# A change to a kernel

A Trainium2 kernel in raw Bass. Each change is traced through the code before it is run; then its result is given, and at the end why.

## The inputs

From the reference program:

~~~python
D_MODEL = 1024
BATCH = 1
SEQ = 128
DEPTH = 1
DEC_BATCH = 1
DEC_SEQ = 128
PAST_LEN = 128
GRID_W = 64
D_S5 = 768
S5_H = 16
N_S5_GROUPS = D_S5 // S5_H
S5_STATE = 64
D_FNET = D_MODEL - D_S5
N_FNET_GROUPS = 4
FNET_GW = D_FNET // N_FNET_GROUPS
N_EXPERTS = 32
TOP_K = 4
D_FF = D_MODEL
SWIGLU_LIMIT = 7.0
SWIGLU_ALPHA = 1.702
RMS_EPS = 1e-6
DT_MIN = 1e-3
DT_MAX = 1e-1
POS_TEMP = 10000.0
kernel_name = 'hymba_s5_fnet_moe_diffusion_step'
_drawn_inputs = setup_inputs
def setup_inputs(seed: int = 0) -> dict:
    key = jax.random.key(seed)
    ks = jax.random.split(key, 32)
    f32 = jnp.float32
    def nrm(k, shape, scale):
        return scale * jax.random.normal(k, shape, f32)
    G, P, H, E, D = N_S5_GROUPS, S5_STATE, S5_H, N_EXPERTS, D_MODEL
    lam_im = jnp.broadcast_to(jnp.pi * jnp.arange(P, dtype=f32), (DEPTH, 2, G, P)) + nrm(ks[7], (DEPTH, 2, G, P), 0.01)
    return {
        'x_prompt': nrm(ks[0], (BATCH, SEQ, D), 1.0),
        'x_sample': nrm(ks[1], (DEC_BATCH, DEC_SEQ, D), 1.0),
        'c': nrm(ks[2], (DEC_BATCH, D), 1.0),
        'state_s5_re': nrm(ks[3], (DEC_BATCH, DEPTH, 2, G, P), 0.3),
        'state_s5_im': nrm(ks[4], (DEC_BATCH, DEPTH, 2, G, P), 0.3),
        'c_ctx': nrm(ks[5], (D,), 1.0),
        'w_ada': nrm(ks[6], (DEPTH, D, 6 * D), D ** -0.5),
        'b_ada': nrm(ks[8], (DEPTH, 6 * D), 0.01),
        'norm1_g': 1.0 + nrm(ks[9], (DEPTH, D), 0.02),
        'w_in': nrm(ks[10], (DEPTH, D, D), D ** -0.5),
        's5_lam_re': -0.5 + nrm(ks[11], (DEPTH, 2, G, P), 0.01),
        's5_lam_im': lam_im,
        's5_log_dt': jax.random.uniform(ks[12], (DEPTH, 2, G), f32, math.log(DT_MIN), math.log(DT_MAX)),
        's5_b_re': nrm(ks[13], (DEPTH, 2, G, P, H), (2 * H) ** -0.5),
        's5_b_im': nrm(ks[14], (DEPTH, 2, G, P, H), (2 * H) ** -0.5),
        's5_c_re': nrm(ks[15], (DEPTH, 2, G, H, P), (2 * P) ** -0.5),
        's5_c_im': nrm(ks[16], (DEPTH, 2, G, H, P), (2 * P) ** -0.5),
        's5_d': nrm(ks[17], (DEPTH, D_S5), 1.0),
        's5_w_glu': nrm(ks[18], (DEPTH, D_S5, D_S5), D_S5 ** -0.5),
        'w_fnet': nrm(ks[19], (DEPTH, N_FNET_GROUPS, FNET_GW, FNET_GW), FNET_GW ** -0.5),
        'w_out': nrm(ks[20], (DEPTH, D, D), D ** -0.5),
        'norm2_g': 1.0 + nrm(ks[21], (DEPTH, D), 0.02),
        'w_router': nrm(ks[22], (DEPTH, D, E), D ** -0.5),
        'b_router': nrm(ks[23], (DEPTH, E), 0.01),
        'w_gate': nrm(ks[24], (DEPTH, E, D, D_FF), D ** -0.5),
        'b_gate': nrm(ks[25], (DEPTH, E, D_FF), 0.01),
        'w_up': nrm(ks[26], (DEPTH, E, D, D_FF), D ** -0.5),
        'b_up': nrm(ks[27], (DEPTH, E, D_FF), 0.01),
        'w_down': nrm(ks[28], (DEPTH, E, D_FF, D), D_FF ** -0.5),
        'b_down': nrm(ks[29], (DEPTH, E, D), 0.01),
        'norm_f_g': 1.0 + nrm(ks[30], (D,), 0.02),
    }
def setup_inputs(seed=0):
    import zlib
    import numpy as np
    out = dict(_drawn_inputs(seed))
    spreads = {}
    factors = {'s5_lam_re': 3.835,
     'b_router': 3.139,
     'b_gate': 8.0,
     'b_up': 8.0,
     'b_down': 8.0,
     'norm_f_g': 2.764}
    for name, (base, spread) in spreads.items():
        noise = np.random.default_rng([zlib.crc32(name.encode()), seed]).standard_normal(out[name].shape)
        drawn = base * np.exp(spread * noise) if base else spread * noise
        out[name] = __import__('jax').numpy.asarray(drawn.astype(out[name].dtype))
    for name, factor in factors.items():
        out[name] = (out[name] * factor).astype(out[name].dtype)
    return out
~~~

## The kernel

This version passes the check below. Parts that the changes do not touch are left out, as marked.

~~~python
import math
from contextlib import ExitStack
import numpy as np
import concourse.bass as bass
from concourse import mybir
F32 = mybir.dt.float32
BF16 = mybir.dt.bfloat16
I32 = mybir.dt.int32
ALU = mybir.AluOpType
ACT = mybir.ActivationFunctionType
AX = mybir.AxisListType
P = 128
D = 1024
# ... lines 14 to 22 left out
NCT = DS5 // P
TC = 2 * NC
NE = 32
SL_ = 32
NR = NE + 4 * 2 * L // SL_
NRT = NR + 1
HALF = 512
QU = D // 4
MODW = 256
EPS = 1e-6
# ... lines 33 to 37 left out
NSLOT = 12
# ... lines 39 to 45 left out
CW = _w
# ... lines 47 to 60 left out
    tt = CH * (r % NC) + r // NC
# ... lines 62 to 92 left out
def laid_out(x):
# ... lines 94 to 107 left out
    w_ada = x['w_ada'][0].reshape(2, 4, P, 6, D).transpose(3, 0, 2, 1, 4).reshape(6, 2, P, 4 * D)
    w_glu = channel_rows(channel_rows(x['s5_w_glu'][0]).T).T
    w_out = np.concatenate([channel_rows(x['w_out'][0][:DS5]), x['w_out'][0][DS5:]])
    biases = np.concatenate([x['b_gate'][0], x['b_up'][0], x['b_down'][0]], axis=1)
    down = x['w_down'].reshape(1, NE, 4, P, 2, D).transpose(0, 1, 3, 2, 4, 5).reshape(1, NE, D, D)
    return [("constants", constant_tile(x['w_fnet'])), ("positions", position_table()),
            ("tokens", token_rows(x['x_prompt'][0], x['x_sample'][0])), ("params", params), ("b", bt), ("c", ct),
            ("rows", rows), ("skip", skip.reshape(2, HS, NP * HS)), ("w_ada", w_ada), ("w_in5", by_partition(x['w_in'][0][:, :DS5], KD)),
            ("w_inf", by_partition(x['w_in'][0][:, DS5:], KD)),
# ... lines 117 to 123 stand in the diff
    with ctx:
        BASE = 128 + SCRATCH
        SLOT = 4 * D * 4
        RING = BASE
        A_OFF = RING + 3 * SLOT
# ... lines 129 to 133 left out
        X_OFF = RING + 11 * SLOT
        HT_OFF = X_OFF + 8192
        F_OFF = RING + NSLOT * SLOT
        def at(name, off, shape, dt=F32):
            n = int(np.prod(shape[1:])) * (2 if dt == BF16 else 4)
            assert off + n <= 229344, name
            return nc.alloc_sbuf_tensor_at(name, shape, dt, offset=off)
        ring = [at(f"ring{i}", RING + i * SLOT, [P, 4, D]) for i in range(NSLOT)]
        HOME = (((9, 10), (5, 6), (3, 4)), ((7, 8), (1, 2), (11, 0)))
# ... lines 143 to 156 left out
        zT = at("zT", A_OFF, [P, NCT, 256])
# ... lines 158 to 169 left out
        x_tok = at("x_tok", X_OFF, [P, 2, D])
# ... lines 171 to 184 left out
        CO = F_OFF + 8192 + 6144
        cst = at("cst", CO, [P, CW])
        CB = CO + _C["triu"][0] * 4
        otmp = at("otmp", CO + _C["ccbd"][0] * 4, [P, HALF])
        selT = at("selT", CB, [P, 2 * P])
# ... lines 190 to 194 left out
        MD = CO + CW * 4
        mod = at("mod", MD, [P, 6 * MODW])
# ... lines 197 to 201 left out
        ys = at("ys", MD + 4096, [P, QU])
# ... lines 203 to 207 left out
        GA = MD + 6 * MODW * 4
# ... lines 209 to 217 left out
        comb = at("comb", GA + 1600, [P, 2, NE])
        r1c = at("r1c", GA + 1856, [P, 8])
        cnt = at("cnt", GA + 1888, [NE, 8])
        cmp = at("cmp", GA + 1920, [NE, 68])
        tbl = at("tbl", GA + 2208, [1, 168], I32)
        brt_f = at("brt_f", GA + 3008, [1, 68])
        full_rounds = at("full_rounds", GA + 3296, [NE, 8])
        rsm = at("rsm", GA + 3328, [P, 2, 2])
# ... lines 226 to 243 stand in the diff
                S[name] = ctx.enter_context(nc.semaphore(name))
            return S[name]
        N_T = 10
# ... lines 247 to 253 stand in the diff
            first[n_] = len(bank_of)
            for i_ in range(k_ if isinstance(k_, int) else len(k_)):
                b_ = len(bank_of) % NB if isinstance(k_, int) else k_[i_]
                bank_of.append(b_)
                turn_of.append(uses[b_])
                uses[b_] += 1
        bank_full = sem("bank_full")
        bank_drained = [sem(f"bank_drained{b}") for b in range(8)]
        def bank(stage, i=0):
            return ps[:, bank_of[first[stage] + i], :]
        def claim(pe, stage, i=0):
            n = first[stage] + i
            if turn_of[n]:
                pe.wait_ge(bank_drained[bank_of[n]], turn_of[n])
            return bank(stage, i)
        def filled(eng, stage, i=0):
            eng.wait_ge(bank_full, first[stage] + i + 1)
            return bank(stage, i)
        def drained(ins, stage, i=0):
            ins.then_inc(bank_drained[bank_of[first[stage] + i]], 1)
        def emptied(eng, stage, i=0):
# ... lines 275 to 280 stand in the diff
        EARLY = (((1, 0), 0), ((1, 1), 1), ((0, 0), 2), ((0, 1), SPARE), ((2, 0), 2), ((2, 1), 0), ((3, 0), 2), ((3, 1), 0),
                 ((4, 0), 2), ((4, 1), 1), ((5, 0), 0), ((5, 1), 2))
        early_home, early_turn, seen = {}, {}, [0] * 4
# ... lines 284 to 294 left out
        def mod_bank(j):
            b, col = ((5, 0), (7, 0), (6, 0), (6, 1), (7, 0), (5, 0))[j]
            return ps[:, b, col * MODW:(col + 1) * MODW]
        block = ctx.enter_context(nc.Block())
        def tok_rows(j, s):
            b = (j % 2) * 64 + s * 32
            return slice(b, b + 32), j // 2
        def store_tokens(eng, j):
            for s, t in ((0, y_prompt), (1, y_sample)):
                rows, tau = tok_rows(j, s)
# ... lines 305 to 310 stand in the diff
            a, b = HOME[turn][m]
            return b != a + 1
        def tile_of(turn, m, k):
            a, b = HOME[turn][m]
            return (ring[a] if k < 4 else ring[b])[:, k % 4] if apart(turn, m) else pairs[a][:, k]
# ... lines 316 to 326 left out
        def _(sp):
            def load(dst, src, s):
                sp.dma_start(dst, src).then_inc(sem(s), 16)
            def early(unit):
                h, turn = early_home[unit], early_turn[unit]
                if turn:
                    sp.wait_ge(early_used[h], turn)
# ... lines 334 to 381 left out
            load(wout[:, :, :].rearrange("p k c -> p (k c)"), w_out, "wout_in")
            def prefetch(e, m):
                load_matrix(W3[m][0, e], e, m)
            def load_matrix(w, turn, m):
                a, b = HOME[turn][m]
                sp.dma_start(pairs[a][:, :, :].rearrange("p k c -> p (k c)"), whole(w)).then_inc(unit_in[turn][m], 16)
# ... lines 388 to 398 stand in the diff
                load(rb[32 * b:32 * b + 32, :, :].rearrange("p n d -> p (n d)"),
                     mods_dram[b % 2:b % 2 + 1, 0:3, :].rearrange("s j d -> s (j d)").broadcast_to([32, 3 * D]), "rb_in")
            sp.wait_ge(bank_full, first["y"] + 3)
            prefetch(0, 0)
            sp.wait_ge(sem("bias_ready"), 1)
            sp.wait_ge(bank_full, first["zT"] + 3)
            prefetch(0, 1)
# ... lines 406 to 418 stand in the diff
            load_half(w_down[0, 1], 1, 1)
# ... lines 420 to 426 stand in the diff
                    for m in range(2):
                        sp.wait_ge(unit_used[m], done)
                        load_matrix(W3[m][0, bass.ds(e, 1)].rearrange("e f c -> (e f) c"), turn, m)
                    down = w_down[0, bass.ds(e, 1)].rearrange("e f c -> (e f) c")
                    if turn == 0:
                        sp.wait_ge(unit_used[3], done)
                        load_matrix(down, turn, 2)
                    else:
# ... lines 435 to 446 stand in the diff
            sp.wait_ge(sem("y_out"), 16 * 8)
        def loc_out(copy, b, i, d):
            kb, r, g2 = i // 4, i // 2 % 2, i % 2
            at0, rows = g2 * G + 16 * kb, slice(64 * d, 64 * d + 64)
            chunks = b[rows].rearrange("p (c x) -> p c x", x=16)
            return copy(SL[rows, 1:NC + 1, r, at0:at0 + 16], chunks[:, ::-1, :] if d else chunks)
        def uc_out(copy, b, tau, n, jj):
            return copy(uc[:, 24 * n:24 * n + 24, 2 * tau + jj, :],
# ... lines 455 to 458 left out
        def one_stream(a, s):
            return a.rearrange("p (a s c) -> p a s c", s=2, c=NC)[:, :, s, :]
# ... lines 461 to 466 left out
        def _(pool):
            pool.memset(mod[:, :], 0.0).then_inc(sem("cleared"), 1)
# ... lines 469 to 483 left out
            pool.wait_ge(sem("mod_sums"), 3)
# ... lines 485 to 487 left out
            for s in range(2):
                pool.tensor_tensor(wrs[:, :, s, :], wrt[:, :, :], modT2[:, 1, :, s].unsqueeze(2).broadcast_to([P, KD, NE]),
                                   ALU.mult).then_inc(sem("wrs_ready"), 1)
            pool.wait_ge(sem("rb_in"), 16 * 4)
            for tau in range(2):
                pool.wait_ge(sem("x2_ready"), 2 * tau + 2)
                if tau:
                    pool.wait_ge(sem("h2_ready"), 2)
                pool.tensor_tensor(h_mid[:, :], x_tok[:, tau, :], rb[:, 2, :], ALU.mult).then_inc(sem("hg_ready"), 1)
# ... lines 497 to 504 left out
        def _(pe):
            ident = C("ident")
# ... lines 507 to 509 left out
            def full(ins):
                ins.then_inc(bank_full, 1)
            def mod_half(j, b_):
                out = mod_bank(j)
                w = early_wait(pe, (j, b_))
                for k in range(4):
                    kk = 4 * b_ + k
                    for q in range(4):
                        ins = pe.matmul(out[32 * q:32 * q + 32, :], cs[:, 2 * kk:2 * kk + 32],
                                        w[:, k, q * MODW:(q + 1) * MODW], start=(kk == 0), stop=(kk == 7 and j < 2),
                                        skip_group_check=True)
                ins.then_inc(early_used[early_home[j, b_]], 1)
                if b_ == 0:
                    return
                if j < 2:
                    pe.wait_ge(early_used[early_home[j, b_]], early_turn[j, b_] + 1)
# ... lines 526 to 594 left out
            pe.wait_ge(bank_drained[6], 1)
# ... lines 596 to 679 left out
            pe.wait_ge(sem("mod_sums"), 3)
            pe.wait_ge(sem("gs2_ready"), 1)
            turn_rows(ps[:, 7, 0:256], 3)
            turn_rows(ps[:, 7, 256:512], 4).then_inc(sem("mT_full"), 1)
# ... lines 684 to 693 left out
            pe.matmul(ps[0:2, 6, 0:NE], C("ones", slice(0, 1))[:, 0:2], brt[:, :], start=False, stop=True,
                      skip_group_check=True).then_inc(sem("lgr_full"), 1)
            pe.wait_ge(sem("wglu_in"), 16)
            pe.wait_ge(sem("zT_ready"), 3)
            for i in range(3):
                b = claim(pe, "glu", i)
                for t in range(2):
                    ct = 2 * i + t
                    for k in range(NCT):
                        ins = pe.matmul(b[:, t * 256:(t + 1) * 256], wglu[:, k, ct * P:(ct + 1) * P], zT[:, k, :],
                                        start=(k == 0), stop=(k == NCT - 1))
                full(ins)
                if i == 1:
# ... lines 707 to 712 stand in the diff
                for k in ks:
                    ins = pe.matmul(b, ycT[:, k, tau * P:(tau + 1) * P], wout[:, k, dh * HALF:(dh + 1) * HALF],
                                    start=(k == first_k), stop=(k == last_k), skip_group_check=True)
                return ins
            def turn_x2(b, tau, i):
                for n in range(4):
                    kt = 4 * i + n
                    ins = tr(b[:, n * P:(n + 1) * P], x_tok[:, tau, kt * P:(kt + 1) * P])
# ... lines 721 to 734 left out
            pe.wait_ge(sem("mod_sums"), 4)
            pe.wait_ge(sem("lgc_ready"), 1)
            pe.wait_ge(sem("x2_ready"), 2)
# ... lines 738 to 741 left out
            pe.wait_ge(sem("wrs_ready"), 2)
# ... lines 743 to 747 left out
            pe.wait_ge(sem("x2_ready"), 3)
            turn_x2(claim(pe, "xT1"), 1, 0)
            full(project_out(o3, 1, 1, range(6, 8), None, KD - 1))
            pe.wait_ge(sem("xT_ready"), 3)
            b = claim(pe, "lg1")
            logits(b, 1, 0)
            pe.wait_ge(sem("x2_ready"), 4)
# ... lines 755 to 760 stand in the diff
                    for dq in range(4):
                        ins = pe.matmul(pX[32 * dq:32 * dq + 32, :], sel[:, tau, :],
                                        h2[:, tau, dq * QU:(dq + 1) * QU], start=(tau == 0), stop=(tau == 1),
                                        skip_group_check=True)
# ... lines 765 to 784 left out
            b = claim(pe, "tb")
            pe.matmul(b[0:1, 0:NRT], C("ones", slice(0, NE))[:, 0:1], cmp[:, 0:NRT], start=True, stop=True)
            pe.matmul(b[0:1, NRT:2 * NRT], cnt[:, 1:2], cmp[:, 0:NRT], start=True, stop=True)
            pe.matmul(b[0:1, 2 * NRT + NE:2 * NRT + NE + 1], cnt[:, 1:2], C("ones", slice(0, NE))[:, 0:1], start=True, stop=True)
            full(pe.matmul(b[0:1, 2 * NRT:2 * NRT + NE], cnt[:, 1:2], C("triu", slice(0, NE))[:, 0:NE],
                           start=True, stop=True))
            turn_x(0)
            pe.wait_ge(sem("tables"), 1)
# ... lines 793 to 811 stand in the diff
                    for k in range(KD):
                        if k == 0:
                            pe.wait_ge(unit_in[turn][m], 16 * pair + 16)
                        for fq in range(4):
                            ins = pe.matmul(out[32 * fq:32 * fq + 32, :], XT[:, k % 2, (k // 2) * 32:(k // 2) * 32 + 32],
                                            tile_of(turn, m, k)[:, fq * QU:(fq + 1) * QU], start=False,
                                            stop=(k == KD - 1), skip_group_check=True)
                    ins.then_inc(unit_used[m], 1)
                    if m == 0:
                        gather(R + 1)
                scatter(R - 1)
                for dq in range(4):
                    ins = pe.matmul(pY[32 * dq:32 * dq + 32, :], selb[:, :], bias3[:, 2, dq * QU:(dq + 1) * QU],
                                    start=True, stop=False, skip_group_check=True)
                ins.then_inc(sem("selb_free"), 1)
                pe.wait_ge(sem("act_ready"), R + 1)
                for n in range(2):
                    ins = tr(pA[:, n * P:(n + 1) * P], acts[:, n::2])
                ins.then_inc(sem("act_turned"), 1)
                turn_x(R + 1)
                pe.wait_ge(sem("selw_ready"), R + 1)
                for tau in range(2):
                    ins = tr(pS[:, tau * P:(tau + 1) * P], selw[:, tau, :, :].rearrange("p a b -> p (a b)"))
# ... lines 835 to 841 stand in the diff
                                        tile_of(turn, 2, k)[:, dq * QU:(dq + 1) * QU], start=False, stop=(k == KD - 1),
                                        skip_group_check=True)
                    if k % 4 == 3:
                        ins.then_inc(unit_used[2 + k // 4], 1)
# ... lines 846 to 859 stand in the diff
            def copy_signal(dst, src, stage, i, s):
                drained(act.copy(dst, src), stage, i)
                emptied(act, stage, i)
# ... lines 863 to 871 left out
            act.copy(P4[0:64, :, :, :], Ap[0:64, :, 3::-1, :]).then_inc(sem("P4_ready"), 1)
            act.copy(P4[64:128, :, :, :], Ap[64:128, :, 0:4, :]).then_inc(sem("P4_ready"), 1)
            copy_signal(cst[:, _C["ccbd"][0]:_C["ccbd"][0] + 512], filled(act, "m12"), "m12", 0, "m12_ready")
            act.copy(Aj[0:64, :, :, :], Ap[0:64, :, 1:5, :]).then_inc(sem("tables_laid"), 1)
            act.copy(Aj[64:128, :, :, :], Ap[64:128, :, 4:0:-1, :]).then_inc(sem("tables_laid"), 1)
# ... lines 877 to 880 left out
            act.copy(a4(0, 0), per_stream(Ap[:, 0, 4, :])).then_inc(sem("tables_laid"), 1)
            act.copy(a4(0, 1), per_stream(Ap[:, 0, 4, :])).then_inc(sem("tables_laid"), 1)
            act.copy(a4(1, 0), per_stream(Ap[:, 1, 4, :])).then_inc(sem("tables_laid"), 1)
            act.mul(a4(1, 1), per_stream(Ap[:, 1, 4, :]), -1.0).then_inc(sem("tables_laid"), 1)
            act.wait_ge(sem("pos_added"), 1)
            for tau in range(2):
                act.activation(h_tok[:, tau, :], x_tok[:, tau, :], ACT.Square, scale=D ** -0.5, accum_out=ss[:, tau:tau + 1])\
                    .then_inc(sem("ss_ready"), 1)
            act.wait_ge(sem("ss_ready"), 2)
            act.activation(ss[:, 4:6], ss[:, 0:2], ACT.Sqrt, bias=EPS).then_inc(sem("rms_ready"), 1)
            act.wait_ge(sem("rs_ready"), 1)
            for tau in range(2):
                act.mul(h_tok[:, tau, :], x_tok[:, tau, :], ss[:, 6 + tau:7 + tau]).then_inc(sem("h_ready"), 1)
            def gt_out(r, stage, i, at):
                b = filled(act, stage, i)
                drained(act.copy(GT[:, r, 4 * at:4 * at + 4, :], b.rearrange("p (k x) -> p k x", x=P)), stage, i)
# ... lines 897 to 902 left out
            for k in (0, 1, 4, 5):
                b = filled(act, "hT", k // 2)[:, (k % 2) * 256:(k % 2 + 1) * 256]
                for s in range(2):
                    act.activation(one_stream(hT[:, k, :], s), one_stream(b, s), ACT.Identity, scale=modT1[:, 0, k, s:s + 1],
                                   bias=modT1[:, 1, k, s:s + 1]).then_inc(sem("hT_act"), 1)
                if k % 2 == 1:
                    act.wait_ge(sem("hT_act"), 4 * (k // 4 + 1))
                    act.sem_inc(bank_drained[bank_of[first["hT"] + k // 2]], 1)
            def uc_halves(n):
                for tau in range(2):
                    b = filled(act, f"u{n}", tau)
                    uc_out(act.copy, b, tau, n, 0).then_inc(sem("uc_ready"), 1)
                    drained(uc_out(act.copy, b, tau, n, 1), f"u{n}", tau)
# ... lines 916 to 925 left out
            act.copy(bb[fwd, :, :, 0, :], gm[fwd, :, :, 3, :]).then_inc(sem("bb_laid"), 1)
            act.copy(bb[bwd, :, :, 1, :], gm[bwd, :, :, 0, :]).then_inc(sem("bb_laid"), 1)
            act.copy(bb[fwd, 0, :, 2, :], gm[fwd, 0, :, 3, :]).then_inc(sem("bb_laid"), 1)
            act.copy(bb[bwd, 0, :, 2, :], gm[bwd, 0, :, 0, :]).then_inc(sem("bb_laid"), 1)
            act.mul(bb[fwd, 1, :, 2, :], gm[fwd, 1, :, 3, :], -1.0).then_inc(sem("bb_laid"), 1)
            act.mul(bb[bwd, 1, :, 2, :], gm[bwd, 1, :, 0, :], -1.0).then_inc(sem("bb_laid"), 1)
# ... lines 932 to 937 left out
            for i in range(12):
                loc_out(act.copy, filled(act, "loc", i), i, 0).then_inc(sem("loc_ready_act"), 1)
            def mod_sum(j):
                act.wait_ge(sem("mod_filled"), max(j, 3) + 1)
                act.activation(mod[:, j * MODW:(j + 1) * MODW], mod_bank(j), ACT.Identity, bias=1.0 if j == 4 else 0.0)\
                    .then_inc(sem("mod_sums"), 1)
# ... lines 944 to 948 left out
            drained(ins, "uf")
            emptied(act, "uf")
            act.sem_inc(sem("ufT_ready"), 1)
            def lay_states(t, halves=(0, 1)):
                act.wait_ge(sem("state"), t + 3)
                for d in halves:
                    state_rows(act.copy, t, d).then_inc(sem("states_laid"), 1)
# ... lines 956 to 976 left out
            for kb in range(3):
                b = filled(act, "y", kb)
                drained(act.activation(Zg[:, kb, :, :].rearrange("p j (k h) -> p k j h", h=HS),
# ... lines 980 to 991 left out
            for kb in range(3):
                b = filled(act, "zT", kb)
                drained(zt_out(act.copy, b, kb), "zT", kb)
                emptied(act, "zT", kb)
                act.sem_inc(sem("zT_ready"), 1)
            act.copy(lgr[:, NE:NE + 2], C("eye", slice(0, 2))[:, 0:2]).then_inc(sem("lgr_ready"), 1)
            act.wait_ge(sem("lgr_full"), 1)
            act.copy(lgr[:, 0:NE], ps[0:2, 6, 0:NE]).then_inc(sem("lgr_ready"), 1)
            for i in range(3):
                if i == 2:
                    act.wait_ge(sem("lgc_full"), 1)
                    act.copy(lgc[:, :], ps[:, 6, 256:256 + NE + 2]).then_inc(sem("lgc_ready"), 1)
                b = filled(act, "glu", i)
                drained(act.activation(ycT[:, 2 * i:2 * i + 2, :], b.rearrange("p (t x) -> p t x", x=256), ACT.Sigmoid),
# ... lines 1006 to 1011 stand in the diff
                for g2 in range(2):
                    act.dma_start(t.rearrange("a b d (k g) p -> (a b g) k d p", g=2)[g2],
                                  fso[NP * g2:NP * g2 + NP, r, :].rearrange("k (d p) -> k d p", d=2))\
                        .then_inc(sem("state_out"), 16)
            def norm2(tau):
                act.wait_ge(sem("x2_ready"), 2 * tau + 2)
                act.activation(h2[:, tau, :], x_tok[:, tau, :], ACT.Square, scale=D ** -0.5, accum_out=ss[:, tau:tau + 1])\
                    .then_inc(sem("ss_ready"), 1)
                act.wait_ge(sem("ss_ready"), 3 + tau)
                act.activation(ss[:, 4 + tau:5 + tau], ss[:, tau:tau + 1], ACT.Sqrt, bias=EPS).then_inc(sem("rms_ready"), 1)
            def scale_row(tau):
                act.wait_ge(sem("hg_ready"), tau + 1)
                act.wait_ge(sem("rs_ready"), tau + 2)
                act.mul(h_mid[:, :], h_mid[:, :], ss[:, 6 + tau:7 + tau]).then_inc(sem("hr_ready"), 1)
            norm2(0)
            scale_row(0)
            for tau, i, stage, n in ((0, 0, "xT0", 0), (0, 1, "xT0", 1), (1, 0, "xT1", 0)):
                b = filled(act, stage, n)
                copy_signal(hT[:, 4 * i:4 * i + 4, tau * P:(tau + 1) * P], b.rearrange("p (k x) -> p k x", x=P),
                            stage, n, "xT_ready")
            norm2(1)
# ... lines 1033 to 1042 stand in the diff
            empty_x(0)
            act.wait_ge(sem("tables"), 1)
            total = act.value_load(tbl[0:1, 2 * NRT + NE:2 * NRT + NE + 1], min_val=NE, max_val=NR)
            with act.Fori(0, total) as R:
                act.wait_ge(sem("gcl_ready"), R + 1)
# ... lines 1048 to 1064 stand in the diff
            act.wait_ge(sem("state_out"), 64)
        @block.vector
        def _(dve):
            n_ = [0]
            def link(ins):
                n_[0] += 1
                ins.then_inc(sem("dve_chain"), 1)
                dve.wait_ge(sem("dve_chain"), n_[0])
            def tt(o, a, b_, op):
                link(dve.tensor_tensor(o, a, b_, op))
# ... lines 1075 to 1146 left out
            dve.wait_ge(sem("rms_ready"), 1)
            link(dve.reciprocal(ss[:, 6:8], ss[:, 4:6]))
            dve.sem_inc(sem("rs_ready"), 1)
# ... lines 1150 to 1159 left out
            dve.sem_inc(bank_drained[bank_of[first["m1T"]]], 1)
            for k in (2, 3, 6, 7):
                b = filled(dve, "hT", k // 2)[:, (k % 2) * 256:(k % 2 + 1) * 256]
                for s in range(2):
                    dve.tensor_scalar(one_stream(hT[:, k, :], s), one_stream(b, s), modT1[:, 0, k, s:s + 1],
                                      modT1[:, 1, k, s:s + 1], ALU.mult, ALU.add).then_inc(sem("hT_dve"), 1)
                if k % 2 == 1:
                    dve.wait_ge(sem("hT_dve"), 4 * (k // 4 + 1))
                    dve.sem_inc(bank_drained[bank_of[first["hT"] + k // 2]], 1)
# ... lines 1169 to 1193 left out
            for i in range(12):
                link(loc_out(dve.tensor_copy, filled(dve, "loc", i), i, 1))
                dve.wait_ge(sem("loc_ready_act"), i + 1)
                dve.sem_inc(bank_drained[bank_of[first["loc"] + i]], 1)
            def both(step):
                return SL[:, step, :, :]
            for step in range(NC):
# ... lines 1201 to 1203 left out
                dve.tensor_tensor(both(step + 1), both(step + 1), scan_p[:, :, :], ALU.add).then_inc(sem("state"), 1)
# ... lines 1205 to 1221 left out
            def residual(tau, dh, stage, i=0):
# ... lines 1223 to 1225 left out
                dve.sem_inc(bank_drained[bank_of[first[stage] + i]], 1)
                tt(x_tok[:, tau, h], x_tok[:, tau, h], otmp[:, :], ALU.add)
                dve.sem_inc(sem("x2_ready"), 1)
            def scales(tau):
                dve.wait_ge(sem("rms_ready"), 2 + tau)
                link(dve.reciprocal(ss[:, 6 + tau:7 + tau], ss[:, 4 + tau:5 + tau]))
                dve.sem_inc(sem("rs_ready"), 1)
                tt(rsm[:, tau, :], lgc[:, NE:NE + 2], ss[:, 6 + tau:7 + tau].broadcast_to([P, 2]), ALU.mult)
            def logits(tau):
# ... lines 1235 to 1239 left out
                dve.sem_inc(bank_drained[bank_of[first[f"lg{tau}"]]], 1)
# ... lines 1241 to 1250 left out
            dve.sem_inc(bank_drained[bank_of[first["xT2"]]], 1)
# ... lines 1252 to 1276 left out
            dve.sem_inc(bank_drained[bank_of[first["rk"]]], 1)
# ... lines 1278 to 1284 left out
            dve.sem_inc(bank_drained[bank_of[first["cu"]]], 1)
            link(dve.tensor_scalar(cmp[:, 0:NRT], C("iota", slice(0, NE))[:, 0:NRT], cnt[:, 4:5], None, ALU.is_ge))
            dve.sem_inc(sem("cmp_ready"), 1)
            def bias_row(e):
                dve.tensor_copy(selb[:, :], cst[0:96, bass.ds(e + _C["eye"][0], 1)].broadcast_to([96, SL_]))\
                    .then_inc(sem("selb_ready"), 1)
            bias_row(0)
            dve.memset(ys[:, :], 0.0).then_inc(sem("ys_ready"), 1)
            b = filled(dve, "tb")
            link(dve.tensor_scalar(tbl[:, 0:NRT], b[0:1, 0:NRT], float(NE - 1), None, ALU.min))
            tt(brt_f[:, 0:NRT], C("iota", slice(0, 1))[:, 0:NRT], b[0:1, NRT:2 * NRT], ALU.subtract)
            link(dve.tensor_scalar(tbl[:, NRT:2 * NRT], brt_f[:, 0:NRT], float(SL_), None, ALU.mult))
# ... lines 1297 to 1303 stand in the diff
            lo = _C["iota"][0]
            def expert_of(r):
                e = dve.value_load(tbl[0:1, bass.ds(r, 1)], min_val=0, max_val=NE - 1)
# ... lines 1307 to 1314 left out
            def select_weighted(r):
                e, slots = expert_of(r)
                for tau in range(2):
                    ins = dve.tensor_scalar(selw[:, tau, :, :], slots.unsqueeze(1).broadcast_to([P, 4, SL_]),
# ... lines 1319 to 1324 stand in the diff
                select_weighted(R)
                dve.wait_ge(unit_used[0], R + 1)
                dve.tensor_scalar(gcl[:, :], pG, 7.0, None, ALU.min).then_inc(sem("gcl_ready"), 1)
                dve.wait_ge(unit_used[1], R + 1)
                dve.tensor_scalar(upc[:, :], pU, 7.0, -7.0, ALU.min, ALU.max).then_inc(sem("upc_ready"), 1)
                dve.wait_ge(sem("upc_ready"), R + 1)
                dve.wait_ge(sem("gcl_ready"), R + 1)
                dve.scalar_tensor_tensor(out=upc[:, :], in0=upc[:, :], scalar=1.0, in1=gcl[:, :], op0=ALU.add,
                                         op1=ALU.mult).then_inc(sem("glin_ready"), 1)
                dve.wait_ge(sem("glin_ready"), R + 1)
                dve.wait_ge(sem("sgm_ready"), R + 1)
                dve.tensor_tensor(acts[:, :], upc[:, :], sgm[:, :], ALU.mult).then_inc(sem("act_ready"), 1)
                dve.wait_ge(sem("selb_free"), R + 1)
                bias_row(e1)
                dve.wait_ge(sem("act_turned"), R + 1)
# ... lines 1340 to 1361 stand in the diff
    from concourse.bass_utils import run_bass_kernel_spmd
    nc = bacc.Bacc("TRN2", target_bir_lowering=False, num_devices=1, dynamic_dma_scratch_size=SCRATCH)
    arrays, args = {}, []
    for name, a in laid_out({k: np.asarray(v) for k, v in inputs.items()}):
        a = np.ascontiguousarray(a)
        arrays[f"in_{name}"] = a
        args.append(nc.dram_tensor(f"in_{name}", a.shape, mybir.dt.from_np(a.dtype), kind="ExternalInput").ap())
# ... lines 1369 to 1373 left out
~~~

## The check

Each version is built for the chip and then run in the instruction-level simulator with its race detector on. The run must end, and the outputs must be finite and agree with the reference within bounds. A version can fail by a data race, a semaphore race, a deadlock, NaN or inf, wrong values, a read of memory that it has not written, or a refusal by the build. The simulator fills memory that was never written with NaN and refuses most reads of bytes that still belong to an earlier tile.

## Change 1, to the kernel above

~~~diff
--- before.py
+++ after.py
@@ -117,7 +117,7 @@
             ("w_glu", by_partition(w_glu, NCT)), ("w_out", by_partition(w_out, KD)),
             ("biases", np.tile(biases, (3, 1))), ("w_router", by_partition(x['w_router'][0], KD)),
             ("b_router", x['b_router']), ("w_gate", x['w_gate']), ("w_up", x['w_up']), ("w_down", down),
-            ("norm_f_g", x['norm_f_g'])]
+            ("norm_f_g", np.tile(x['norm_f_g'], (P, 1)))]
 def build(nc, cst_d, pos_d, x_d, params_d, b_d, c_d, rows_d, skip_d, w_ada, w_in5, w_inf, w_glu, w_out, biases, w_router,
           b_router, w_gate, w_up, w_down, norm_f_g, y_prompt, y_sample, new_re, new_im):
     ctx = ExitStack()
@@ -226,18 +226,18 @@
         cs = at("cs", GA + 3584, [P, 46])
         ss = at("ss", GA + 3584 + 192, [P, 8])
         wrt = at("wrt", GA + 3584 + 224, [P, KD, NE])
-        END = RING + HOME[0][0][0] * SLOT
-        x_end = at("x_end", END, [P, 2, D])
-        g2s = at("g2s", END + 8192, [P, D])
-        gfs = at("gfs", END + 12288, [P, D])
+        gate2 = (at("gate2_ctx", MD + 5 * 1024, [P, QU]), at("gate2_lat", GA + 3584 + 224, [P, QU]))
+        g2x = at("g2x", GA, [P, QU])
+        slot_w = at("slot_w", GA + 1024, [P, 2])
+        slot_s = at("slot_s", GA + 1056, [P, 2])
+        gfs = at("gfs", RING + HOME[0][0][0] * SLOT, [P, D])
         yo = at("yo", RING + SLOT, [P, 2, D])
-        sq_end = at("sq_end", RING + SLOT + 8192, [P, D])
+        sq_end = at("sq_end", RING + SLOT + 8192, [P, 4, HALF])
         def C(name, rows=slice(None)):
             a, b = _C[name]
             return cst[rows, a:b]
         ps = ctx.enter_context(nc.psum_tensor("ps", [P, 8, HALF], F32))
-        x_dram = nc.dram_tensor("x_between", [P, 2 * D], F32, kind="Internal").ap()
-        mods_dram = nc.dram_tensor("mod_rows_kept", [2, 4, D], F32, kind="Internal").ap()
+        mods_dram = nc.dram_tensor("mod_rows_kept", [2, 3, D], F32, kind="Internal").ap()
         S = {}
         def sem(name):
             if name not in S:
@@ -247,7 +247,7 @@
         NB = 5
         STAGES = (("m12", 1), ("hT", 4), ("gt0", (6, 0)), ("m1T", (7,)), ("u0", (0, 1)), ("gt0b", (2, 3, 4, 5)), ("gt1", 6),
                   ("u1", 2), ("U", 3), ("loc", 12), ("uf", 1), ("Z", 2), ("K", 4), ("yf", 1), ("y", 3), ("fin", 1),
-                  ("zT", 3), ("glu", (2, 3, 4)), ("o", (0, 1, 2)), ("xT0", (5, 6)), ("lg0", (4,)), ("xT1", (5,)),
+                  ("zT", 3), ("glu", (2, 3, 4)), ("g2", (7,)), ("o", (0, 1, 2)), ("xT0", (5, 6)), ("lg0", (4,)), ("xT1", (5,)),
                   ("o3", (3,)), ("xT2", (6,)), ("lg1", (7,)), ("rk", (5,)), ("cu", (7,)), ("tb", (4,)))
         first, bank_of, turn_of, uses = {}, [], [], [0] * 8
         for n_, k_ in STAGES:
@@ -275,6 +275,8 @@
             n = first[stage] + i
             eng.wait_ge(bank_drained[bank_of[n]], turn_of[n] + 1)
         OUT = [[ps[:, dq, tau * QU:(tau + 1) * QU] for dq in range(4)] for tau in range(2)]
+        def out_half(h):
+            return ps[:, 2 * h:2 * h + 2, :].rearrange("p q (t c) -> p q t c", t=2)
         pG, pU, pX, pY = (ps[:, b, 0:QU] for b in (4, 5, 6, 7))
         pA, pS, pT = (ps[:, b, QU:2 * QU] for b in (4, 5, 6))
         SPARE = 3
@@ -305,6 +307,8 @@
                 eng.dma_start(t[0].rearrange("(c j) d -> j c d", j=CH)[j], yo[rows, tau, :]).then_inc(sem("y_out"), 16)
         W3 = (w_gate, w_up, w_down)
         UNITS = ("gate", "up", "down", "down_end")
+        LAST = NE // 2 - 1
+        last_in = [sem(f"last_expert_row{k}_in") for k in range(4)]
         unit_in = [[sem(f"{turn}_expert_{u}_in") for u in UNITS] for turn in ("even", "odd")]
         unit_used = [sem(f"expert_{u}_used") for u in UNITS]
         def apart(turn, m):
@@ -388,11 +392,11 @@
             def load_half(w, turn, b):
                 sp.dma_start(ring[HOME[turn][2][b]][:, :, :].rearrange("p k c -> p (k c)"), half(w, b))\
                     .then_inc(unit_in[turn][2 + b], 16)
-            sp.wait_ge(sem("mod_sums"), 4)
+            sp.wait_ge(sem("mod_sums"), 3)
             sp.wait_ge(sem("gs2_ready"), 1)
             for s in range(2):
                 load(mods_dram[s].rearrange("j (q i) -> q j i", q=4),
-                     mod[s:P:32, 2 * MODW:6 * MODW].rearrange("q (j i) -> q j i", j=4), "mods_out")
+                     mod[s:P:32, 2 * MODW:5 * MODW].rearrange("q (j i) -> q j i", j=3), "mods_out")
             sp.wait_ge(early_used[0], seen[0])
             sp.wait_ge(sem("mods_out"), 16 * 2)
             for b in range(4):
@@ -406,13 +410,10 @@
             sp.wait_ge(sem("yc_ready"), 3)
             prefetch(0, 2)
             prefetch(1, 0)
-            sp.wait_ge(sem("x2_ready"), 2)
-            load(x_dram[:, 0:D], x_tok[:, 0, :], "kept")
             sp.wait_ge(bank_full, first["o3"] + 1)
             prefetch(1, 1)
             sp.wait_ge(sem("x2_ready"), 4)
-            load(x_dram[:, D:2 * D], x_tok[:, 1, :], "kept")
-            sp.wait_ge(sem("kept"), 16 * 2)
+            sp.wait_ge(sem("x2_seeded"), 1)
             sp.wait_ge(bank_full, first["lg1"] + 1)
             sp.wait_ge(sem("h2_ready"), 4)
             load_half(w_down[0, 1], 1, 0)
@@ -420,7 +421,7 @@
             def rounds_before(e):
                 return sp.value_load(tbl[0:1, bass.ds(e + 2 * NRT, 1)], min_val=1, max_val=NR)
             sp.wait_ge(sem("tables"), 1)
-            with sp.Fori(1, NE // 2) as pair:
+            with sp.Fori(1, LAST) as pair:
                 for turn in range(2):
                     e = 2 * pair + turn
                     done = rounds_before(e - 1)
@@ -435,12 +436,25 @@
                         for b in range(2):
                             sp.wait_ge(unit_used[2 + b], done)
                             load_half(down, turn, b)
-            done = rounds_before(NE - 1)
-            sp.wait_ge(unit_used[0], done)
-            for b in range(4):
-                load(g2s[32 * b:32 * b + 32, :], mods_dram[b % 2:b % 2 + 1, 3, :].broadcast_to([32, D]), "gate2_back")
-            load(x_end[:, :, :].rearrange("p t d -> p (t d)"), x_dram, "x_back")
-            load(gfs[:, :], norm_f_g.rearrange("(a d) -> a d", a=1).broadcast_to([P, D]), "gainf_back")
+            done = rounds_before(NE - 3)
+            for m in range(2):
+                sp.wait_ge(unit_used[m], done)
+                load_matrix(W3[m][0, NE - 2], 0, m)
+            sp.wait_ge(unit_used[3], done)
+            load_matrix(w_down[0, NE - 2], 0, 2)
+            done = rounds_before(NE - 2)
+            for m in range(2):
+                sp.wait_ge(unit_used[m], done)
+                load_matrix(W3[m][0, NE - 1], 1, m)
+            sp.wait_ge(unit_used[2], done)
+            load_half(w_down[0, NE - 1], 1, 0)
+            sp.wait_ge(unit_used[0], rounds_before(NE - 1))
+            load(gfs[:, :], norm_f_g, "gainf_in")
+            sp.wait_ge(unit_used[3], done)
+            for k in range(4):
+                sp.dma_start(ring[HOME[1][2][1]][:, k, :],
+                             w_down[0, NE - 1].rearrange("(p b k) c -> b p k c", p=P, b=2)[1][:, k, :])\
+                    .then_inc(last_in[k], 16)
             sp.wait_ge(sem("y_ready"), 1)
             for j in (0, 1):
                 store_tokens(sp, j)
@@ -707,6 +721,14 @@
                     pe.wait_ge(sem("lgr_ready"), 2)
                     pe.matmul(ps[:, 6, 256:256 + NE + 2], C("ssel", slice(0, 2)), lgr[:, :], start=True, stop=True)\
                         .then_inc(sem("lgc_full"), 1)
+            pe.wait_ge(sem("mod_sums"), 4)
+            b = claim(pe, "g2")
+            for st in range(2):
+                for q in range(4):
+                    one_row = ident[:, 32 * q + st:32 * q + st + 1].broadcast_to([P, 32])
+                    ins = pe.matmul(b[32 * q:32 * q + 32, st * QU:(st + 1) * QU], one_row, mod[:, 5 * MODW:6 * MODW],
+                                    start=True, stop=True, skip_group_check=True)
+            full(ins)
             pe.wait_ge(sem("wout_in"), 16)
             pe.wait_ge(sem("yf_ready"), 1)
             def project_out(b, tau, dh, ks, first_k, last_k):
@@ -755,6 +777,11 @@
             turn_x2(claim(pe, "xT2"), 1, 1)
             pe.wait_ge(sem("xT_ready"), 4)
             full(logits(b, 1, 1))
+            for dq in range(4):
+                pe.wait_ge(bank_drained[dq], uses[dq])
+                ins = pe.matmul(ps[:, dq, :], ident, x_tok[:, :, dq * QU:(dq + 1) * QU], start=True, stop=False,
+                                skip_group_check=True)
+            ins.then_inc(sem("x2_seeded"), 1)
             def gather(r):
                 pe.wait_ge(sem("sel_ready"), r + 1)
                 for tau in range(2):
@@ -793,19 +820,19 @@
             total = pe.value_load(tbl[0:1, 2 * NRT + NE:2 * NRT + NE + 1], min_val=NE, max_val=NR)
             def scatter(r):
                 pe.wait_ge(sem("ys_ready"), r + 2)
-                pe.wait_ge(sem("selT_ready"), r + 2)
+                pe.wait_ge(sem("selT_ready"), 2 * r + 4)
                 for tau in range(2):
                     for dq in range(4):
                         rows = slice(32 * dq, 32 * dq + 32)
                         ins = pe.matmul(OUT[tau][dq], selT[rows, tau * P:(tau + 1) * P], ys[rows, :],
                                         start=False, stop=False, skip_group_check=True)
                 ins.then_inc(sem("scattered"), 1)
-            def expert_round(R, pair, turn):
+            def expert_round(R, pair, turn, last=False):
                 pe.wait_ge(sem("XT_ready"), R + 1)
                 pe.wait_ge(sem("selb_ready"), R + 1)
                 for m, out in ((0, pG), (1, pU)):
                     if m == 1:
-                        pe.wait_ge(sem("selT_ready"), R + 1)
+                        pe.wait_ge(sem("selT_ready"), 2 * R + 2)
                     for fq in range(4):
                         pe.matmul(out[32 * fq:32 * fq + 32, :], selb[:, :], bias3[:, m, fq * QU:(fq + 1) * QU],
                                   start=True, stop=False, skip_group_check=True)
@@ -835,7 +862,9 @@
                 ins.then_inc(sem("sel_turned"), 1)
                 pe.wait_ge(sem("actT_ready"), R + 1)
                 for k in range(KD):
-                    if k == 0 or k == 4 and apart(turn, 2):
+                    if last and k > 3:
+                        pe.wait_ge(last_in[k - 4], 16)
+                    elif k == 0 or k == 4 and apart(turn, 2):
                         pe.wait_ge(unit_in[turn][2 + k // 4], 16 * pair + 16)
                     for dq in range(4):
                         ins = pe.matmul(pY[32 * dq:32 * dq + 32, :], actT[:, k % 2, (k // 2) * 32:(k // 2) * 32 + 32],
@@ -846,14 +875,17 @@
             for bb_ in range(8):
                 if uses[bb_]:
                     pe.wait_ge(bank_drained[bb_], uses[bb_])
-            pe.wait_ge(sem("out_cleared"), 4)
             def round_start(e):
                 return pe.value_load(tbl[0:1, bass.ds(e + 2 * NRT, 1)], min_val=0, max_val=NR)
-            with pe.Fori(0, NE // 2) as pair:
+            with pe.Fori(0, LAST) as pair:
                 for turn in range(2):
                     e = 2 * pair + turn
                     with pe.Fori(round_start(e), round_start(e + 1)) as R:
                         expert_round(R, pair, turn)
+            with pe.Fori(round_start(NE - 2), round_start(NE - 1)) as R:
+                expert_round(R, LAST, 0)
+            with pe.Fori(round_start(NE - 1), round_start(NE)) as R:
+                expert_round(R, LAST, 1, last=True)
             scatter(total - 1)
         @block.scalar
         def _(act):
@@ -1006,6 +1038,12 @@
                         "glu", i)
                 emptied(act, "glu", i)
                 act.sem_inc(sem("sg_ready"), 1)
+            act.wait_ge(sem("wrs_ready"), 2)
+            b = filled(act, "g2")
+            act.copy(gate2[0][:, :], b[:, 0:QU]).then_inc(sem("gate2_ready"), 1)
+            drained(act.copy(gate2[1][:, :], b[:, QU:2 * QU]), "g2")
+            emptied(act, "g2")
+            act.sem_inc(sem("gate2_ready"), 1)
             act.activation(ss[:, 2:3], ss[:, 4:5], ACT.Sqrt)
             act.wait_ge(sem("fso_ready"), 1)
             for r, t in ((0, new_re), (1, new_im)):
@@ -1033,10 +1071,6 @@
             scale_row(1)
             act.wait_ge(sem("lmax_ready"), 1)
             act.activation(ex[:, :, :], eq[0][:, :, :], ACT.Exp).then_inc(sem("ex_ready"), 1)
-            for b_ in range(4):
-                act.wait_ge(bank_drained[b_], uses[b_])
-                act.mul(ps[:, b_, :].rearrange("p (a x) -> p a x", x=P), C("ident").unsqueeze(1).broadcast_to([P, 4, P]), 0.0)\
-                    .then_inc(sem("out_cleared"), 1)
             def empty_x(r):
                 act.wait_ge(sem("gathered"), r + 1)
                 act.copy(Xs[:, :], pX).then_inc(sem("Xs_ready"), 1)
@@ -1048,17 +1082,23 @@
                 act.activation(sgm[:, :], gcl[:, :], ACT.Sigmoid, scale=1.702).then_inc(sem("sgm_ready"), 1)
                 empty_x(R + 1)
                 act.wait_ge(sem("sel_turned"), R + 1)
-                act.copy(selT[:, :], pS).then_inc(sem("selT_ready"), 1)
-                act.wait_ge(unit_used[3], R + 1)
-                act.copy(ys[:, :], pY).then_inc(sem("ys_ready"), 1)
+                for st in range(2):
+                    act.activation(one_stream(selT[:, :], st), one_stream(pS, st), ACT.Identity,
+                                   accum_out=slot_w[:, st:st + 1]).then_inc(sem("selT_ready"), 1)
             act.activation(ss[:, 2:3], ss[:, 6:7], ACT.Sqrt)
-            for tau in range(2):
-                act.wait_ge(sem("x3_ready"), tau + 1)
-                act.activation(sq_end[:, :], x_end[:, tau, :], ACT.Square, scale=D ** -0.5, accum_out=ss[:, tau:tau + 1])\
-                    .then_inc(sem("ss_ready"), 1)
-                act.wait_ge(sem("ss_ready"), 5 + tau)
-                act.activation(ss[:, 4 + tau:5 + tau], ss[:, tau:tau + 1], ACT.Sqrt, bias=EPS).then_inc(sem("rms_ready"), 1)
-            act.wait_ge(sem("y_ready"), 2)
+            act.wait_ge(sem("scattered"), total + 1)
+            for h in range(2):
+                if h:
+                    act.wait_ge(sem("xg_ready"), 1)
+                for tau in range(2):
+                    act.activation(sq_end[:, 2 * h + tau, :].rearrange("p (q c) -> p q c", q=2), out_half(h)[:, :, tau, :], ACT.Square,
+                                   scale=D ** -0.5, accum_out=rsm[:, h, tau:tau + 1]).then_inc(sem("ss_ready"), 1)
+            act.wait_ge(sem("ms_ready"), 1)
+            act.activation(ss[:, 4:6], ss[:, 0:2], ACT.Sqrt, bias=EPS).then_inc(sem("rms_ready"), 1)
+            act.wait_ge(sem("rs_ready"), 4)
+            act.wait_ge(sem("xg_ready"), 2)
+            act.mul(yo[:, 1, :], yo[:, 1, :], ss[:, 7:8]).then_inc(sem("y1_ready"), 1)
+            act.wait_ge(sem("y1_ready"), 1)
             for j in (2, 3):
                 store_tokens(act, j)
             act.wait_ge(sem("y_out"), 16 * 8)
@@ -1297,7 +1337,7 @@
             link(dve.tensor_copy(tbl[:, 2 * NRT:2 * NRT + 1 + NE], b[0:1, 2 * NRT:2 * NRT + 1 + NE]))
             dve.sem_inc(bank_drained[bank_of[first["tb"]]], 1)
             dve.sem_inc(sem("tables"), 1)
-            dve.memset(selT[:, :], 0.0).then_inc(sem("selT_ready"), 1)
+            dve.memset(selT[:, :], 0.0).then_inc(sem("selT_ready"), 2)
             dve.wait_ge(sem("X_turned"), 1)
             dve.tensor_copy(XT[:, :, :], pT.rearrange("p (n x) -> p n x", x=P)).then_inc(sem("XT_ready"), 1)
             total = dve.value_load(tbl[0:1, 2 * NRT + NE:2 * NRT + NE + 1], min_val=NE, max_val=NR)
@@ -1319,6 +1359,7 @@
                                             rank[:, tau, bass.ds(e, 1)], comb[:, tau, bass.ds(e, 1)],
                                             ALU.is_equal, ALU.mult)
                 ins.then_inc(sem("selw_ready"), 1)
+            dve.wait_ge(sem("gate2_ready"), 2)
             with dve.Fori(0, total) as R:
                 dve.wait_ge(sem("gathered"), R + 1)
                 e1 = select(R + 1)
@@ -1340,22 +1381,34 @@
                 dve.tensor_copy(actT[:, :, :], pA.rearrange("p (n x) -> p n x", x=P)).then_inc(sem("actT_ready"), 1)
                 dve.wait_ge(sem("X_turned"), R + 2)
                 dve.tensor_copy(XT[:, :, :], pT.rearrange("p (n x) -> p n x", x=P)).then_inc(sem("XT_ready"), 1)
-                dve.wait_ge(sem("sel_turned"), R + 1)
+                dve.wait_ge(sem("selT_ready"), 2 * R + 4)
+                dve.tensor_scalar(slot_s[:, :], slot_w[:, :], 0.0, None, ALU.is_gt).then_inc(sem("slot_s_ready"), 1)
+                dve.wait_ge(sem("slot_s_ready"), R + 1)
+                dve.tensor_scalar(g2x[:, :], gate2[0][:, :], slot_s[:, 0:1], None, ALU.mult).then_inc(sem("g2x_ready"), 1)
+                dve.wait_ge(sem("g2x_ready"), 2 * R + 1)
+                dve.scalar_tensor_tensor(out=g2x[:, :], in0=gate2[1][:, :], scalar=slot_s[:, 1:2], in1=g2x[:, :],
+                                         op0=ALU.mult, op1=ALU.add).then_inc(sem("g2x_ready"), 1)
+                dve.wait_ge(sem("g2x_ready"), 2 * R + 2)
+                dve.wait_ge(unit_used[3], R + 1)
+                dve.tensor_tensor(ys[:, :], pY, g2x[:, :], ALU.mult).then_inc(sem("ys_ready"), 1)
             dve.wait_ge(sem("scattered"), total + 1)
-            dve.wait_ge(sem("gate2_back"), 16 * 4)
-            for tau in range(2):
-                o = yo[:, tau, :].rearrange("p (q c) -> p q c", q=4)
-                tt(o, ps[:, 0:4, tau * QU:(tau + 1) * QU], g2s[:, :].rearrange("p (q c) -> p q c", q=4), ALU.mult)
-                dve.wait_ge(sem("x_back"), 16)
-                tt(x_end[:, tau, :], x_end[:, tau, :], yo[:, tau, :], ALU.add)
-                dve.sem_inc(sem("x3_ready"), 1)
-            dve.wait_ge(sem("gainf_back"), 16)
-            for tau in range(2):
-                dve.wait_ge(sem("rms_ready"), 4 + tau)
-                link(dve.reciprocal(ss[:, 6 + tau:7 + tau], ss[:, 4 + tau:5 + tau]))
-                link(dve.scalar_tensor_tensor(out=yo[:, tau, :], in0=x_end[:, tau, :], scalar=ss[:, 6 + tau:7 + tau],
-                                              in1=gfs[:, :], op0=ALU.mult, op1=ALU.mult))
-                dve.sem_inc(sem("y_ready"), 1)
+            dve.wait_ge(sem("gainf_in"), 16)
+            for h in (1, 0):
+                if h == 0:
+                    dve.wait_ge(sem("ss_ready"), 6)
+                cols = slice(h * HALF, (h + 1) * HALF)
+                dve.tensor_tensor(yo[:, :, cols].rearrange("p t (q c) -> p q t c", q=2), out_half(h),
+                                  gfs[:, cols].rearrange("p (q c) -> p q c", q=2).unsqueeze(2).broadcast_to([P, 2, 2, QU]),
+                                  ALU.mult).then_inc(sem("xg_ready"), 1)
+            dve.wait_ge(sem("ss_ready"), 8)
+            tt(ss[:, 0:2], rsm[:, 0, :], rsm[:, 1, :], ALU.add)
+            dve.sem_inc(sem("ms_ready"), 1)
+            dve.wait_ge(sem("rms_ready"), 4)
+            link(dve.reciprocal(ss[:, 6:8], ss[:, 4:6]))
+            dve.sem_inc(sem("rs_ready"), 1)
+            dve.wait_ge(sem("xg_ready"), 2)
+            link(dve.tensor_scalar(yo[:, 0, :], yo[:, 0, :], ss[:, 6:7], None, ALU.mult))
+            dve.sem_inc(sem("y_ready"), 1)
 _OUTS = [(1, L, D), (1, L, D), (1, 1, 2, G, ST), (1, 1, 2, G, ST)]
 def kernel(**inputs):
     import concourse.bacc as bacc
~~~

### Trace

1. Hunks in order.
- Host: `norm_f_g` tiled to [P, D].
- Buffers: `x_end`, `g2s`, `x_dram` go. New `gate2` (MD+5120; GA+3808, `wrt`'s address), `g2x` (GA), `slot_w` (GA+1024), `slot_s` (GA+1056). `gfs` at ring 9, `sq_end` [P,4,HALF], `mods_dram` 3 rows.
- Stage "g2" on bank 7; `out_half`; `LAST` = 15, `last_in`.
- SP: mods store after `mod_sums` 3; `x2_seeded` replaces `kept`; loop to LAST, experts 30 and 31 peeled; `gfs` load; four row loads.
- PE: g2 matmuls; seeding of banks 0-3; `selT_ready` waits doubled; `last` path; `out_cleared` gone; peeled loops.
- ACT: `gate2` copies; bank clearing gone; `selT` by activations with `accum_out`; new tail.
- DVE: memset +2; `gate2_ready`; `g2x`, `ys`; new tail.

2. Mods store. Columns 2..4 of `mod` are read after `mod_sums` 3 and `gs2_ready`. PE uses the same pair before `turn_rows(..., 3)` and `turn_rows(..., 4)`, and waits for 4 later; so 3 covers up to j=4 and 4 covers j=5. Shapes: [4,3,256] on both sides. The `rb` load takes `0:3`, inside the new size. Consistent.

3. Stage g2. `full(ins)` sits after glu 2 and before "o", matching STAGES, so `bank_full` indices hold. Bank 7 turns: m1T 0, g2 1, lg1 2, cu 3. `claim` waits `bank_drained7` >= 1. Before g2, bank 7 is also used outside STAGES: `mod_bank(1)`, `mod_bank(4)` and `turn_rows(ps[:, 7, ...])`. `mod_sums` 4 covers the reads of `mod_bank(4)`. Are the `mT_full` readers finished? ACT writes `lgr` after `lgr_full`, PE waits `lgr_ready` 2; the reader of `mT_full` lies in left-out lines. Each matmul is K=128, M=32, N=256, `start=True`, single; clearing bits loses no data. The broadcast stationary column has step 0, inside the range the Trainium skill's "TensorE: Matmul & The Clock Gate" gives for column steps, and fp32 has no fast load. `mod` was fully memset, so no unwritten read.

4. `gate2[0]` aliases `mod[:, 5*MODW:6*MODW]` (5120..6144). ACT writes it after `filled(act, "g2")`, the increment on the last matmul that reads it; matmuls complete in order. `gate2[1]` overlays `wrt` (8·32·4 = 1024 bytes, exactly QU·4). Pool's reads are closed by `act.wait_ge(sem("wrs_ready"), 2)`. Another reader near `lgr_full` on PE precedes g2. `gate2_ready`: +1 on copy 0, +1 after `emptied`; DVE waits 2, the total. Could `wrs_ready` wait on ACT? Pool needs `mod_sums` 3 and `modT2`, earlier work; PE's `wrs_ready` wait comes later. No cycle in the printed lines.

5. Seeding. For each dq, `pe.wait_ge(bank_drained[dq], uses[dq])`, the same condition the removed ACT block used; o and o3 are drained by `residual` before `x2_ready` 4, which PE has passed. rhs `x_tok[:, :, dq*QU:...]` is [P,2,256], 512 columns, one bank, laid as `OUT[tau][dq]`. `start=True` sets all bits; scatters add. `scatter(-1)` uses zero `selT` and zero `ys`. X_OFF is ring 11 = `HOME[1][2][0]`; its load waits `x2_seeded`, `bank_full` lg1 and `h2_ready` 4. `h2_ready` 4 follows `norm2(1)` and pool's `h_mid` read. The removed `kept` and `out_cleared` waits are both replaced.

6. `selT_ready`: 2 after memset, 2R+4 after round R. `scatter(r)` waits 2r+4: r=-1 gives 2, r=0 gives 4, last 2·total+2. All even, so both activations are counted. Overwrite of `selT` in round R: ACT waits `sel_turned` R+1, issued after `scatter(R-1)` on PE. pS shares bank 5 with pU: PE waits 2R+2 before pU, covering round R-1's reads; DVE's pU read precedes `act_ready`, which PE waits before pS. Clean.

7. `slot_w`. Columns of pS are tau·128 + row; `one_stream` splits 256 as a=4, s=2, c=NC=32, matching `tok_rows`. The sum is positive only for the stream owning the slot. DVE reads after 2R+4. Rewrite in R+1 needs `sel_turned` R+2, behind `act_ready` R+2, whose DVE chain starts after `slot_s_ready` R+1 was waited. Does the accumulator output signal with the increment? The same form is in `ss_ready`. `g2x` chain: waits 1, 2 at R=0; 3, 4 at R=1. `g2x` rewritten in R+1 after the `ys` read of R: DVE's later waits `unit_used[0]` R+2 do not follow it directly, but `act_turned` R+2 follows `scatter(R)`, which waits `ys_ready` R+2. Closed. GA..GA+1064 aliases left-out tensors (lines 209-217); their lifetime is not printed.

8. `ys` and pY. DVE waits `unit_used[3]` R+1, the last pY matmul; `ys` was read by `scatter(R-1)`, earlier on PE. Next pY write follows `scatter(R)` and its `ys_ready` wait. One PSUM input only. pY partition 32dq+slot carries columns dq·256, and `gate2` partition 32q+· carries `mod` row 32q+st, quarter q: aligned.

9. Peeled loads. Loop ends at pair 14 (e=29). Expert 30 waits `rounds_before(29)`, raising `unit_in[0]` to 256 = 16·15+16; the loop's `done = rounds_before(e - 1)` against `NE - 3` = 29 for e=30: with e-1 = 29, equal. Expert 31 uses 30. `tbl` index 2NRT+32 is written. `gfs` into ring 9 after `unit_used[0]` >= `round_start(31)`, i.e. expert 30's gates done; expert 30's gate data landed before use. Row loads into ring 0 wait `unit_used[3]` >= `round_start(30)`, freeing expert 29. View: down row b·512... the host transposes to index p·... as (4,2,P) merged; `(p b k)` must equal `half`, which is left out. PE waits `last_in[k-4]` 16, one DMA each, repeated waits harmless. `round_start(31)` >= 31, reachable without ring 0. No deadlock.

10. Tail. `yo`, `sq_end` fill ring 1 (8192+8192 = 16384), expert 31's up weights, dead after `scattered`. PSUM: ACT h=0 reads banks 0,1 while DVE h=1 reads 2,3. ACT h=1 waits `xg_ready` 1; DVE h=0 waits `ss_ready` 6 (4 earlier + 2). The Trainium skill's "PSUM — Partial Sum Buffer" forbids even read-read on one bank; banks stay disjoint. `xg_ready` 1 comes from DVE's first of two in-order instructions; the second is behind `ss_ready` 6, and ACT's wait 1 may see either, both from one engine. `ss_ready` 6 cannot be met by h=1 increments before h=0's, same engine. `rsm[:, h, tau]` summed gives `ss[:, tau]`. `rms_ready` 1+2+1 = 4; `rs_ready` 1+2+1 = 4. j=0,1 store tau 0 after `y_ready`; j=2,3 tau 1 after `y1_ready`. The dummy `Sqrt` reads `ss[:, 6:7]`; the reciprocal rewrite follows `rms_ready` 4, later on ACT. `ss[:, 0:2]` write follows `ss_ready` 8. The 4-D DVE operands have three free dims.

11. Weighing. No printed line gives a certain fault. Open risks are unseen: GA aliases, bank 7's `mT_full` reader, the `half` view. The riskiest new access is the weight load over `x_tok` against the seeding matmuls, closed by `sp.wait_ge(sem("x2_seeded"), 1)`. The forecast is a pass.

Verdict before the run: it passes the check (chance of passing: 66 in 100).

### Result

The version passed the check. It also gave the right result on a Trainium2 chip.

## Why change 1 passed

A near version failed with a data race:

~~~text
RaceCondition: Single-core race (core 0)
WRITE(sq_end_154) without proper synchronization with prior op WRITE(sq_end_154) which is Activation instruction #334, but this WRITE is only synchronized with Activation instructions through #332.
Prior Instruction I-2565 : ACT Activation wait:S[scattered]>=R[Activation_tmp_2562] out=[dt.float32@sq_end_154_set:[[1024, 128], [1, 1024]], dt.float32@ss_145_set:[[8, 128], [1, 1]]] in=[dt.float32@ps_set:[[4096, 128], [512, 4], [1, 256]], 0, 0.03125, 0] func=ActivationFunctionType.Square  update:S[ss_ready]++1
[cut]
~~~

From that version to this one:

~~~diff
--- before.py
+++ after.py
@@ -233,5 +233,5 @@
         gfs = at("gfs", RING + HOME[0][0][0] * SLOT, [P, D])
         yo = at("yo", RING + SLOT, [P, 2, D])
-        sq_end = at("sq_end", RING + SLOT + 8192, [P, D])
+        sq_end = at("sq_end", RING + SLOT + 8192, [P, 4, HALF])
         def C(name, rows=slice(None)):
             a, b = _C[name]
@@ -276,4 +276,6 @@
             eng.wait_ge(bank_drained[bank_of[n]], turn_of[n] + 1)
         OUT = [[ps[:, dq, tau * QU:(tau + 1) * QU] for dq in range(4)] for tau in range(2)]
+        def out_half(h):
+            return ps[:, 2 * h:2 * h + 2, :].rearrange("p q (t c) -> p q t c", t=2)
         pG, pU, pX, pY = (ps[:, b, 0:QU] for b in (4, 5, 6, 7))
         pA, pS, pT = (ps[:, b, QU:2 * QU] for b in (4, 5, 6))
@@ -1086,8 +1088,11 @@
             act.activation(ss[:, 2:3], ss[:, 6:7], ACT.Sqrt)
             act.wait_ge(sem("scattered"), total + 1)
-            for tau in range(2):
-                act.activation(sq_end[:, :].rearrange("p (q c) -> p q c", q=4), ps[:, 0:4, tau * QU:(tau + 1) * QU], ACT.Square,
-                               scale=D ** -0.5, accum_out=ss[:, tau:tau + 1]).then_inc(sem("ss_ready"), 1)
-            act.wait_ge(sem("ss_ready"), 6)
+            for h in range(2):
+                if h:
+                    act.wait_ge(sem("xg_ready"), 1)
+                for tau in range(2):
+                    act.activation(sq_end[:, 2 * h + tau, :].rearrange("p (q c) -> p q c", q=2), out_half(h)[:, :, tau, :], ACT.Square,
+                                   scale=D ** -0.5, accum_out=rsm[:, h, tau:tau + 1]).then_inc(sem("ss_ready"), 1)
+            act.wait_ge(sem("ms_ready"), 1)
             act.activation(ss[:, 4:6], ss[:, 0:2], ACT.Sqrt, bias=EPS).then_inc(sem("rms_ready"), 1)
             act.wait_ge(sem("rs_ready"), 4)
@@ -1389,7 +1394,14 @@
             dve.wait_ge(sem("scattered"), total + 1)
             dve.wait_ge(sem("gainf_in"), 16)
-            for tau in range(2):
-                dve.tensor_tensor(yo[:, tau, :].rearrange("p (q c) -> p q c", q=4), ps[:, 0:4, tau * QU:(tau + 1) * QU],
-                                  gfs[:, :].rearrange("p (q c) -> p q c", q=4), ALU.mult).then_inc(sem("xg_ready"), 1)
+            for h in (1, 0):
+                if h == 0:
+                    dve.wait_ge(sem("ss_ready"), 6)
+                cols = slice(h * HALF, (h + 1) * HALF)
+                dve.tensor_tensor(yo[:, :, cols].rearrange("p t (q c) -> p q t c", q=2), out_half(h),
+                                  gfs[:, cols].rearrange("p (q c) -> p q c", q=2).unsqueeze(2).broadcast_to([P, 2, 2, QU]),
+                                  ALU.mult).then_inc(sem("xg_ready"), 1)
+            dve.wait_ge(sem("ss_ready"), 8)
+            tt(ss[:, 0:2], rsm[:, 0, :], rsm[:, 1, :], ALU.add)
+            dve.sem_inc(sem("ms_ready"), 1)
             dve.wait_ge(sem("rms_ready"), 4)
             link(dve.reciprocal(ss[:, 6:8], ss[:, 4:6]))
~~~

The tail was the weak place: ACT runs Squares into `sq_end` with no wait for the one before to complete. In the near version both trips of `for tau in range(2)` wrote all of `sq_end[:, :]`. The message names I-2565, which waits on `scattered` and writes 1024 columns, so it is the tau=0 Square; the only other printed write of `sq_end` in that version is the tau=1 Square, so that is the later one. The deciding rule comes from the message: two ACT instructions that write the same bytes need proper synchronization, a wait or an explicit drain between them, even though they are on one engine. Before the change, `act.wait_ge(sem("ss_ready"), 5 + tau)` stood between them.

This version makes `sq_end` `[P, 4, HALF]` and writes `sq_end[:, 2 * h + tau, :]`: four disjoint slices, 8192 bytes in all. No printed line reads `sq_end`, so that overlap alone was likely harmless on a chip (not run).

The near version also let ACT and DVE read `ps[:, 0:4, ...]` together after `scattered`. The Trainium skill's "PSUM — Partial Sum Buffer" says two engines on one bank and quadrant collide, reads included; the message does not report this (not run on a chip). Here `out_half` gives ACT banks 0,1 while DVE takes 2,3, and they swap only after `act.wait_ge(sem("xg_ready"), 1)` and `dve.wait_ge(sem("ss_ready"), 6)`.

The trace in hindsight. Step 10 rightly closed the bank swap between ACT and DVE, which is not the fault that the message reports. It sized `sq_end` but did not check that the four Squares write disjoint slices, which is what the near version lacked; step 11 named the load over `x_tok` as riskiest instead. Step 9 is false in "as (4,2,P) merged": `transpose(0, 1, 3, 2, 4, 5)` merges rows as (P,4,2), which fits `(p b k)`. Steps 2, 3, 7 and 9 rested on left-out lines: which j `mod_sums` 3 covers, the `mT_full` reader, the GA aliases, `half`. The pass and the right result on the chip settle those for the runs made.

To carry over. When a change removes the wait between consecutive `accum_out` activations, check that their main outputs go to different bytes, even scratch that nothing reads. When ACT and DVE are released by the same semaphore onto PSUM, check that they read different banks or different quadrants until a wait swaps them.
